# A change to a kernel

A Trainium2 kernel in raw Bass. Each change is traced through the code before it is run; then its result is given, and at the end why.

## The inputs

From the reference program:

~~~python
D_MODEL = 1024
BATCH = 1
SEQ = 512
DEPTH = 1
D_MIX = D_MODEL
ATTN_WIDTH = D_MIX // 2
SSM_WIDTH = D_MIX - ATTN_WIDTH
QK_NOPE_DIM = 128
QK_ROPE_DIM = 64
V_HEAD_DIM = 128
N_ATTN_HEADS = ATTN_WIDTH // V_HEAD_DIM
Q_RANK = D_MODEL // 4
KV_RANK = D_MODEL // 8
ROPE_THETA = 10000.0
Q_BLOCK = 128
SSM_GROUP_CH = 16
SSM_GROUPS = SSM_WIDTH // SSM_GROUP_CH
SSM_STATE = 64
DT_MIN = 1e-3
DT_MAX = 1e-1
EPS = 1e-6
SPLITS = (Q_RANK, KV_RANK, QK_ROPE_DIM, ATTN_WIDTH, SSM_WIDTH, SSM_WIDTH)
D_IN = sum(SPLITS)
DEPTH_2 = 2
HEAD_DIM = 64
N_NSA_HEADS = 8
N_NSA_KV = 2
NSA_GROUP = N_NSA_HEADS // N_NSA_KV
N_FOX_HEADS = 8
MIX_WIDTH = (N_NSA_HEADS + N_FOX_HEADS) * HEAD_DIM
N_BRANCH = 3
CMP_LEN = 32
CMP_STRIDE = 16
CMP_HIDDEN = 256
SEL_BLOCK = 64
SEL_TOPK = 16
WINDOW = 512
SEL_Q_BLOCK = 32
ROPE_THETA_2 = 500000.0
ROPE_DIMS = HEAD_DIM // 4
D_FF = 4 * D_MODEL
NORM_EPS = 1e-6
NEG_INF = -1e30
FORCED_SCORE = 1e4
NSA_Q_COLS = N_NSA_HEADS * HEAD_DIM
def setup_inputs(seed=0):
    out = dict(first_inputs(seed))
    for name, value in second_inputs(seed + 1).items():
        if name != "x":
            out[name + "_2"] = value
    return out
def setup_inputs(seed=0):
    import zlib
    import numpy as np
    out = dict(_drawn_inputs(seed))
    spreads = {}
    factors = {'s5_lam_re': 200.0,
     'b_glu': 8.0,
     'b_nsa_gate_2': 36.326,
     'cmp_pos_k_2': 8.0,
     'cmp_b1_k_2': 64.0,
     'cmp_b2_k_2': 200.0,
     'cmp_b1_v_2': 8.0,
     'cmp_b2_v_2': 6.528,
     's5_lam_im': 24.896,
     's5_log_dt': 26.168,
     's5_b_re': 34.376,
     's5_b_im': 34.432,
     's5_c_re': 34.008,
     's5_c_im': 34.472}
    for name, (base, spread) in spreads.items():
        noise = np.random.default_rng([zlib.crc32(name.encode()), seed]).standard_normal(out[name].shape)
        drawn = base * np.exp(spread * noise) if base else spread * noise
        out[name] = __import__('jax').numpy.asarray(drawn.astype(out[name].dtype))
    for name, factor in factors.items():
        out[name] = (out[name] * factor).astype(out[name].dtype)
    return out
~~~

## The kernel

This version passes the check below. Parts that the changes do not touch are left out, as marked.

~~~python
from contextlib import ExitStack
from collections import namedtuple
import numpy as np
import concourse.bass as bass
from concourse import mybir
F32 = mybir.dt.float32
F32R = mybir.dt.float32r
I32 = mybir.dt.int32
ALU = mybir.AluOpType
ACT = mybir.ActivationFunctionType
AX_X = mybir.AxisListType.X
P = 128
SEQ = 512
D = 1024
T = SEQ // P
KD = D // P
EPS = 1e-6
Q_RANK, KV_RANK, ROPE1 = 256, 128, 64
H1, NOPE, VD = 4, 128, 128
WIDE = 512
G, CH, ST = 32, 16, 64
L = 8
NC = SEQ // L
NQ, GQ = 4, 8
SCALE1 = float(NOPE + ROPE1) ** -0.5
# ... lines 26 to 28 left out
CMP_LEN, CMP_STRIDE, CMP_HID = 32, 16, 256
NCMP = (SEQ - CMP_LEN) // CMP_STRIDE + 1
# ... lines 31 to 39 left out
NS = 8
# ... lines 41 to 47 left out
    half = HD // 4 // 2
# ... lines 49 to 55 left out
def swap_matrix(block, half, sign=1.0):
# ... lines 57 to 62 left out
def constants():
# ... lines 64 to 66 left out
    tok = np.arange(SEQ).reshape(T, P).T
# ... lines 68 to 90 left out
        self.free = []
ONE_SEMS = (
    "par_in par_ps par dt_e par_exp amp "
    "u_ps u_sb uT_ps uT gs_ps gs za_ps za_sq za_rstd zn znT_ps znT ga_ps ga "
# ... lines 95 to 101 stand in the diff
PI2_A = 6.28125
PI2_B = float(np.float32(int((TWO_PI - PI2_A) * 2 ** 22) / 2 ** 22))
# ... lines 104 to 109 left out
def one_units(a, unit, colblock, quad, t_blocks, sem):
# ... lines 111 to 113 left out
    quad("gs", [((0, 512), t_blocks(w, (c_gs, c_gs + 512)))], sem.gs_ps, T)
    quad("za", [((0, 448), t_blocks(w, (c_q, 448)))], sem.za_ps, T)
    quad("ga", [((0, 512), t_blocks(w, (c_ga, c_ga + 512)))], sem.ga_ps, T)
# ... lines 117 to 121 left out
    unit("uq", 4, pieces, sem.rq_ps, 2)
    unit("ukv", 1, [(None, a["w_ukv"][0])], sem.v1_ps, T)
    quad("glu", [((0, 512), t_blocks(a["w_glu"][0], (0, 512)))], sem.glu_ps, T)
    for half in range(2):
        quad(f"wo{half}", [((0, 512), t_blocks(a["w_out"][0], (512 * half, 512 * half + 512)))], sem.out_ps, 6 + 2 * half)
def build(nc, a, out, first=True, second=True):
# ... lines 128 to 140 left out
    with ExitStack() as ctx:
        sem = namedtuple("Semaphores", names)(*[ctx.enter_context(nc.semaphore("s_" + n)) for n in names])
# ... lines 143 to 146 left out
        psum = ctx.enter_context(nc.psum_tensor("ps", [P, 8, 512], F32))
        ps = [psum[:, b, :] for b in range(8)]
        X = sb("X", T, D)
        at_HT = nc.sbuf_base
        HT = sb("HT", KD, SEQ)
        at_WR = nc.sbuf_base
        WR = sb("WR", NS, 1024)
        ident, swap2 = sb("ident", P), sb("swap2", P)
# ... lines 155 to 170 left out
        BIGW = 28672
        at_BIG = nc.sbuf_base
        BIG = sb("BIG", BIGW)
        def parts(name, byte, *free):
            return nc.alloc_sbuf_tensor_at(name, [P, *free], F32R, offset=byte)
        HT_R, WR_R = parts("HT_R", at_HT, KD, SEQ), parts("WR_R", at_WR, NS, 1024)
        def carve(at, *shape):
            n = int(np.prod(shape))
            assert at + n <= BIGW, (at, n)
            v = BIG[:, at:at + n]
            if len(shape) == 2:
                v = v.rearrange("p (a b) -> p a b", b=shape[1])
            if len(shape) == 3:
                v = v.rearrange("p (a b c) -> p a b c", b=shape[1], c=shape[2])
            return v
# ... lines 186 to 190 left out
        Y = carve(8192, T, D)
# ... lines 192 to 203 left out
        HL_MIX = [carve(17408, KD, SEQ), parts("HL_MIX", at_BIG + 4 * 17408, KD, SEQ)]
# ... lines 205 to 213 left out
        R_PRE1, R_QN, R_KVN, R_AO, R_SO = 0, 8, 10, 11, 15
# ... lines 215 to 283 left out
        def block_of(name, pe, width=P):
            return arrived(pe, name).rearrange("p (k c) -> p k c", c=width)
# ... lines 286 to 338 left out
        def product(out_, w, x, start, stop):
            nc.tensor.matmul(out_, w[0], x[0], start=start, stop=False)
            nc.tensor.matmul(out_, w[0], x[1], start=False, stop=False)
            return nc.tensor.matmul(out_, w[1], x[0], start=False, stop=stop)
# ... lines 343 to 373 left out
        def norm_evacuate_one(engine, queue, t, half):
            i = 2 * t + half
            queue.wait_ge(sem.xT, i + 1)
            for k in range(4):
                src = ps[norm_bank(0, t, half)][:, P * k:P * k + P].rearrange("p (c i) -> p i c", i=L)
                dst = HT[:, 4 * half + k, :].rearrange("p (i c) -> p i c", i=L)[:, :, t * (P // L):(t + 1) * (P // L)]
# ... lines 380 to 408 left out
        MIX_ORDER = ((0, 0), (1, 0), (0, 1), (1, 1), (2, 0), (3, 0), (2, 1), (3, 1))
        MLP_ORDER = tuple((t, half) for half in range(2) for t in range(T))
        def in_bank(t, half):
            return 4 * (1 - half) + t
# ... lines 413 to 418 left out
        def post_square(act, w, e, ready):
# ... lines 420 to 425 left out
            nc.scalar.activation(junk2, ps[post_bank(w, t, half)][:], ACT.Square,
                                 accum_out=pss[:, t, half:half + 1]).then_inc(sem.post_sq, 1)
# ... lines 428 to 525 left out
        if first:
            GA, GS = carve(0, T, WIDE), carve(2048, T, WIDE)
            ZT = carve(4096, 4, SEQ)
            YP = carve(6144, T, WIDE)
            ZN = postg[:].rearrange("p (a n) -> p a n", a=2)
# ... lines 531 to 536 left out
            TMP = BIG[:, 17664:17664 + 1152]
# ... lines 538 to 543 left out
            CN = carve(25472, 4, P)
# ... lines 545 to 551 stand in the diff
            LDT = BIG[:, 28176:28240]
            CRE, CIM = BIG[:, 28240:28304], BIG[:, 28304:28368]
            DT_ = BIG[0:CH, 28368:28400]
# ... lines 555 to 561 stand in the diff
            PR1, PT1 = carve(18432, 2, SEQ), carve(19456, 2, SEQ)
# ... lines 563 to 569 stand in the diff
            col = sb("col", 8)
            rows1 = sb("rows1", P, parts=R_NORM)
            swap1, turn = sb("swap1", P), sb("turn", P)
            ass, ams, ars = sb("ass", 2, T), sb("ams", T), sb("ars", 2, T)
        def one_params_dma(act):
            for i, n in enumerate(("s5_lam_re", "s5_lam_im")):
# ... lines 576 to 578 left out
            act.dma_start(LDT, a["s5_log_dt"].rearrange("a d g -> a (d g)").to_broadcast([P, DG])).then_inc(sem.par_in, 16)
            for dst, n in ((col, "c_col"), (swap1, "c_swap1"), (turn, "c_turn")):
                act.dma_start(dst[:], a[n]).then_inc(sem.par_in, 16)
            act.dma_start(DROW, a["s5_d"][0].rearrange("(g h) -> g h", h=CH)).then_inc(sem.par_in, 16)
        def one_bc_dma(act, q):
            if q:
                act.wait_ge(sem.b_bar, q)
                act.wait_ge(sem.cT_ps, q)
            gs_ = slice(GQ * q, GQ * q + GQ)
            for d in range(2):
                re, im = (a[n][0, d, gs_].rearrange("g p h -> p g h") for n in ("s5_b_re", "s5_b_im"))
                for dst, parts in ((B1_, (re, im)), (B2_, (im, re))):
                    for o in range(2):
                        act.dma_start(dst[ST * o:ST * o + ST, GQ * d:GQ * d + GQ, :], parts[o]).then_inc(sem.bc_in, 16)
                re, im = (a[n][0, d, gs_].rearrange("g h p -> (g h) p") for n in ("s5_c_re", "s5_c_im"))
                for order, parts in enumerate(((re, im), (im, re))):
# ... lines 595 to 600 stand in the diff
            pe.wait_ge(sem.hT, 8)
            pe.wait_ge(sem.par_in, N_PAR)
            for i in range(2):
                nc.tensor.transpose(ps[6][:, DG * i:DG * i + DG], LAM[:, i, :], ident[0:DG, 0:DG])
            nc.tensor.transpose(ps[6][0:CH, P:P + G], DROW, ident[0:G, 0:G]).then_inc(sem.par_ps, 1)
            def natural(name, bank, m, width, done, k_from=0, k_to=KD):
                wv = block_of(name, pe, 512)
                for k in range(k_from, k_to):
                    last = nc.tensor.matmul(ps[bank][:, 0:width], HT[:, k, P * m:P * m + P], wv[:, k, 0:width],
                                            start=(k == 0), stop=(k == KD - 1))
# ... lines 611 to 638 stand in the diff
            turn_rows(pe)
            pe.wait_ge(sem.u_sb, T)
            for b in range(4):
                for g in range(8):
                    last = nc.tensor.transpose(ps[b][:, NC * g:NC * g + NC], U8[:, 8 * b + g, :], ident[0:NC, 0:NC])
                last.then_inc(sem.uT_ps, 1)
            pe.wait_ge(sem.par_exp, 1)
            gs(0)
# ... lines 647 to 653 left out
            gs(1, 6, 7)
            s5_pe_taps(pe, 0, 1)
            gs(1, 7, 8)
            s5_pe_minus_i(pe, 0, 1, 0)
            s5_pe_minus_i(pe, 0, 1, 1)
            gs(2)
            s5_pe_outputs(pe, 0)
            s5_pe_front(pe, 1, 0)
# ... lines 662 to 720 stand in the diff
            mix_pe(pe)
        def s5_pe_c(pe, q):
# ... lines 723 to 725 left out
            for j in range(4):
                last = nc.tensor.transpose(ps[5][:, P * j:P * j + P], CN[:, j, :], ident[:])
# ... lines 728 to 795 left out
        def glu_pe(pe):
            pe.wait_ge(sem.ge, 1)
            for m in range(T):
                pe.wait_ge(sem.v1, m + 1)
                for k in range(4):
                    last = nc.tensor.transpose(ps[m][:, P * k:P * k + P], YG[:, m, P * k:P * k + P], ident[:])
                last.then_inc(sem.geT_ps, 1)
            wv = block_of("glu", pe, 512)
            for m in range(T):
                pe.wait_ge(sem.geT, m + 1)
                if m == 0:
                    pe.wait_ge(sem.rq, 2)
                    pe.wait_ge(sem.rope_done, 3)
# ... lines 809 to 814 stand in the diff
            for h in range(H1):
# ... lines 816 to 820 left out
                last.then_inc(sem.qn_ps, 1)
            for r in range(2):
                for k in range(2):
                    c = 768 * k + 512 + P * r
                    last = nc.tensor.matmul(ps[4 + r][:], wq[:, c:c + P], ZT[:, k, :], start=(k == 0), stop=(k == 1))
# ... lines 826 to 864 stand in the diff
                    if w == 0:
# ... lines 866 to 868 left out
                        pe.wait_ge(sem.a_pT, w - 1)
# ... lines 870 to 875 stand in the diff
                    pe.wait_ge(sem.a_pT, w + 1)
                    if m == 0 and h >= 2:
                        pe.wait_ge(sem.a_o, h - 1)
                    for b in range(T):
                        last = nc.tensor.matmul(ps[5 + h % 2][:, P * m:P * m + P], PT1[:, w % 2, P * b:P * b + P],
# ... lines 881 to 909 stand in the diff
        def reduce_angle(x, t1, t2):
            dve_link(TS(t1, x, 1.0 / TWO_PI, ROUND, ALU.mult, ALU.add))
            dve_link(TS(t1, t1, ROUND, None, ALU.subtract))
            for part in (PI2_A, PI2_B, PI2_C):
                dve_link(nc.vector.scalar_tensor_tensor(x, t1, -part, x, ALU.mult, ALU.add))
            dve_link(TS(t1, x, PI_SAFE, -PI_SAFE, ALU.min, ALU.max))
            dve_link(TS(t2, t1, -1.0, None, ALU.mult))
# ... lines 917 to 925 left out
        def one_params(dve):
# ... lines 927 to 936 left out
            dve.wait_ge(sem.trig, 2)
# ... lines 938 to 1048 left out
        def s5_main(dve, q):
# ... lines 1050 to 1071 left out
            for d in range(2):
# ... lines 1073 to 1076 left out
                TT2(flat(SV, d), flat(SV, d), ps[2 + d][:], ALU.subtract).then_inc(sem.turned, 1)
                dve.wait_ge(sem.turned, 4 * q + d + 3)
            nc.vector.tensor_copy(DK[:, 0, 0:1], DK[:, 0, 0:1]).then_inc(sem.state, 1)
        def s5_outputs(act, q):
            for b in range(2):
                act.wait_ge(sem.yT_ps, 2 * q + b + 1)
                src = ps[4 - 2 * b][0:NC, :].rearrange("p (g m i n) -> p i m g n", g=4, m=T, i=2)
                for i in range(2):
                    c = CH * (GQ * q + 4 * b)
                    dst = YP[NC * i:NC * i + NC, :, c:c + 4 * CH].rearrange("p m (g n) -> p m g n", g=4)
                    last = nc.scalar.activation(dst, src[:, i, :, :, :], ACT.Copy)
                last.then_inc(sem.yp, 1)
        def one_dve(dve):
# ... lines 1090 to 1100 left out
            for q in range(NQ):
                s5_main(dve, q)
                if q + 1 < NQ:
# ... lines 1104 to 1124 stand in the diff
            for m in range(T):
                dve.wait_ge(sem.glu_ps, m + 1)
                if m >= 2:
                    dve.wait_ge(sem.glu_y, m - 1)
                TT2(GTMP[:, m % 2, :], ps[4 + m][:], BGLU, ALU.add).then_inc(sem.glu_x, 1)
# ... lines 1130 to 1139 stand in the diff
                    if u >= 4:
                        dve.wait_ge(sem.a_exp, u - 3)
                    nc.vector.tensor_reduce(mn[:, u % 4:u % 4 + 1], ps[u % 3][:], AX_X, ALU.min).then_inc(sem.a_min, 1)
                z = u - 2
                if 0 <= z < NU1:
                    dve.wait_ge(sem.a_pT_ps, z + 1)
# ... lines 1146 to 1151 stand in the diff
                    dve.wait_ge(sem.a_exp, z + 1)
                    r = rg[:, h % 3, 0:4]
                    dve_link(nc.vector.reciprocal(r, rs[:, 4 * h:4 * h + 4]))
# ... lines 1155 to 1175 stand in the diff
            dve.wait_ge(sem.glu_s, m + 1)
            TT2(YG[:, m, :], YG[:, m, :], GTMP[:, m % 2, :], ALU.mult).then_inc(sem.glu_y, 1)
        def one_act(act, post_gain):
# ... lines 1179 to 1186 left out
            for k in range(NK):
                nc.scalar.activation(EA[:, k, :], ER, ACT.Exp, scale=float(k)).then_inc(sem.amp, 1)
            act.wait_ge(sem.par_exp, 2)
            nc.scalar.activation(SN, T1, ACT.Sin).then_inc(sem.trig, 1)
            nc.scalar.activation(CS_, T2, ACT.Sin).then_inc(sem.trig, 1)
            for m in range(T):
                act.wait_ge(sem.u_ps, m + 1)
                for i in range(2):
                    dst = U8[:, :, CH * (2 * m + i):CH * (2 * m + i) + CH]
# ... lines 1196 to 1229 left out
            def outputs(q):
                act.wait_ge(sem.y_ps, q + 1)
# ... lines 1232 to 1244 stand in the diff
                nc.scalar.activation(JUNK_Z[:, 0:128], src[:, 256:384], ACT.Square, accum_out=zss[:, 1:2]).then_inc(sem.za_sq, 1)
                act.wait_ge(sem.za_sq, m + 1)
                if m >= 2:
                    act.wait_ge(sem.znT_ps, m - 1)
                nc.scalar.activation(z[:, 384:448], src[:, 384:448], ACT.Copy)
                nc.scalar.activation(z[:, 448:512], src[:, 384:448], ACT.Copy)
                act.wait_ge(sem.za_rstd, m + 1)
                nc.scalar.activation(z[:, 0:256], src[:, 0:256], ACT.Copy, scale=zrs[:, m, 0:1])
# ... lines 1253 to 1259 stand in the diff
                last.then_inc(sem.znT, 1)
            turned_c(0)
            for b in range(4):
                act.wait_ge(sem.uT_ps, b + 1)
                nc.scalar.activation(UT[:, 8 * b:8 * b + 8, :], ps[b][:].rearrange("p (g c) -> p g c", g=8), ACT.Copy).then_inc(sem.uT, 1)
            weights_turned(0, 0)
            gs(0)
# ... lines 1267 to 1270 left out
            gs(1)
            toeplitz(0)
            gs(2)
            outputs(0)
            weights_turned(1, 0)
            turned_c(1)
# ... lines 1277 to 1355 stand in the diff
        def one_pool(pool):
            for t in range(T):
                norm_rstd(pool, 0, t)
            def za(m):
                pool.wait_ge(sem.za_sq, m + 1)
                pool_link(nc.gpsimd.tensor_scalar(zms[:, 0:1], zss[:, 0:1], 1.0 / Q_RANK, EPS, ALU.mult, ALU.add))
                pool_link(nc.gpsimd.tensor_scalar(zms[:, 1:2], zss[:, 1:2], 1.0 / KV_RANK, EPS, ALU.mult, ALU.add))
                nc.gpsimd.tensor_tensor(zrs[:, m, :], zms, neghalf[:, 0:2], ALU.pow).then_inc(sem.za_rstd, 1)
            for m in range(T):
                za(m)
            for o in range(2):
                for m in range(T):
                    pool.wait_ge(sem.mixer_sq, T * o + m + 1)
                    pool_link(nc.gpsimd.tensor_scalar(ams[:, m:m + 1], ass[:, o, m:m + 1], 1.0 / WIDE, EPS, ALU.mult, ALU.add))
                    nc.gpsimd.tensor_tensor(ars[:, o, m:m + 1], ams[:, m:m + 1], neghalf[:, 0:1], ALU.pow).then_inc(sem.mixer_rstd, 1)
# ... lines 1371 to 1377 left out
        def q_of(kind, h, t):
            tok = slice(P * t, P * t + P)
# ... lines 1380 to 1394 left out
        def two_pe(pe, l):
# ... lines 1396 to 1406 left out
            def natural(n, t, name, width):
                bank_free(n)
                for k in range(KD):
                    w = split(pe, l, (0 if name == "n1" else 12) + k // 2)
                    if name != "n1":
                        w = [v.rearrange("p (k c) -> p k c", c=512) for v in w]
                    x = [v[:, k, P * t:P * t + P] for v in (HT_R, HL_IN[1])]
                    last = product(proj_bank(n)[:, 0:width], x, [v[:, k % 2, :] for v in w], k == 0, k == KD - 1)
                last.then_inc(sem.proj, 1)
# ... lines 1416 to 1425 left out
            def hidden(i):
# ... lines 1427 to 1429 left out
                wv = block_of(f"w1{'kv'[i]}_{l}", pe, CMP_HID)
# ... lines 1431 to 1777 left out
        def two_dve(dve, l):
# ... lines 1779 to 1891 left out
            def mixed_rows(group):
                dve.wait_ge(sem.o_ps, NU2 * l + last_unit(group) + 1)
                dst, src = HL_MIX[0][:, group, :], o_bank(group)[:]
# ... lines 1895 to 1949 left out
        def add_outputs(dve, l, g, half, tiles):
            if g:
                dve.wait_ge(sem.mlp_sum, mlp_count(l, g - 1, half))
            for t in tiles:
                dve.wait_ge(sem.down, down_count(l, g, half, t if (g, half) == LAST_HALF else FG // 2 - 1))
                bank, y = ps[down_bank(g, half) + t][:], Y[:, t, 512 * half:512 * half + 512]
# ... lines 1956 to 2034 left out
        vectors1, vectors2 = [], []
# ... lines 2036 to 2043 left out
        small = [(swap2[:], a["c_swap2"]), (tri[:], a["c_tri"]), (cos2[:], a["c_cos2"]), (sin2[:], a["c_sin2"]),
                 (cmask[:], a["c_cmask"].rearrange("p (t n) -> p t n", t=T)), (valid[:], a["c_valid"])]
        for l in range(DEPTH):
            small += [(gbias[:, l, :], a["b_nsa_gate_2"][l:l + 1, :].to_broadcast([P, NGATE])),
                      (b2v[:, l, :], a["cmp_b2_v_2"][l:l + 1, :].to_broadcast([P, HD])),
                      (w2k[:, l, :, 0:HD], a["cmp_w2_k_2"][l].rearrange("(j p) d -> p j d", p=P)),
                      (w2k[:, l, :, HD:P], a["cmp_w2_k_2"][l].rearrange("(j p) d -> p j d", p=P)),
                      (w2v[:, l, :, :], a["cmp_w2_v_2"][l].rearrange("(j p) d -> p j d", p=P))]
        N_ROWS1, N_SMALL = 16 * len(vectors1), 16 * len(small)
        N_ROWS = N_ROWS1 + 16 * (len(vectors2) + 3)
        def turn_rows(pe):
            pe.wait_ge(sem.rows_in, N_ROWS)
            nc.tensor.transpose(ps[4][:, 0:ROWS], rows[:], ident[:]).then_inc(sem.cols_ps, 1)
        def copy_cols(dve):
# ... lines 2058 to 2064 left out
        def load_small(queue):
            queue.wait_ge(sem.rows_in, N_ROWS1)
# ... lines 2067 to 2071 left out
            for dst, src in small:
                queue.dma_start(dst, src).then_inc(sem.small_in, 16)
        block = ctx.enter_context(nc.Block())
        @block.sync
        def _(sp):
            for t in range(T):
                sp.dma_start(X[:, t, :], a["x"][P * t:P * t + P, :]).then_inc(x_in[t], 16)
            if first:
                one_params_dma(sp)
            for u in units:
# ... lines 2082 to 2091 stand in the diff
                for where, src in u.pieces:
                    dst = slots(u)
                    if where is not None:
                        width = 512 if u.slots == 4 else P
                    if where is not None and where[0] == "q":
                        _, c, h, n = where
                        dst = dst[:, c:c + h * n].rearrange("p (h n) -> p h n", h=h)
                    elif where is not None:
                        dst = dst.rearrange("p (k c) -> p k c", c=width)[:, 0:src.shape[1], where[0]:where[0] + where[1]]
                    elif len(src.shape) == 3:
                        dst = dst.rearrange("p (k c) -> p k c", c=src.shape[2])[:, 0:src.shape[1], :]
                    else:
                        dst = dst[:, 0:src.shape[1]]
                    sp.dma_start(dst, src).then_inc(wring[u.slot], 16)
            sp.wait_ge(sem.out_done, 16 * T)
# ... lines 2107 to 2194 left out
~~~

## The check

Each version is built for the chip and then run in the instruction-level simulator with its race detector on. The run must end, and the outputs must be finite and agree with the reference within bounds. A version can fail by a data race, a semaphore race, a deadlock, NaN or inf, wrong values, a read of memory that it has not written, or a refusal by the build. The simulator fills memory that was never written with NaN and refuses most reads of bytes that still belong to an earlier tile. The race detector takes semaphore waits and drains, with what follows from them, as order. Queue order serves between TensorE's matmuls and transposes, except in the row-tile case below; on another engine it does not order a compute instruction's write after an earlier compute instruction's read, whatever the distance. It also counts as data races, when nothing orders them, two engines on one PSUM bank and 32-partition quadrant, reads included; two matmuls from different row tiles of one tiling mode into one bank and quadrant; and two Pool instructions in which different Q7 cores both read or both write the same 16 partitions, the cores being counted from each operand's start partition. A wait on an engine's compute instruction covers its earlier compute instructions. Most reads of SBUF or PSUM bytes last written under another tensor's name are refused, padding included.

## Change 1, to the kernel above

~~~diff
--- before.py
+++ after.py
@@ -95,7 +95,7 @@
     "pos_in angle trig rope_ps rope_done "
     "bc_in cT_ps cT b_bar m1 m1T_ps w1T m3 tap_ps tap_sb taps toep st_ps st_sb turn_ps turned state y_ps y_sb yT_ps yp "
     "ge geT_ps geT glu_ps glu_x glu_s glu_y mixer_sq mixer_rstd ssm_o "
-    "qn_ps qn rq_ps rq kn_ps kn v1_ps v1 "
+    "qn_ps score_hi rq_ps rq kn_ps score_lo v1_ps v1 "
     "a_s_ps a_min a_exp a_pT_ps a_pT a_o_ps a_o at_o "
     "m1ix_ps m1ix").split()
 TWO_PI = 2 * np.pi
@@ -545,7 +545,6 @@
             AR, AI = carve(25984, NK, DG), carve(26560, NK, DG)
             WP = BIG[:, 27136:27136 + 2 * 6 * DG].rearrange("p (a n g) -> p a n g", a=2, n=6)
             YS = BIG[:, 8192:8192 + 512]
-            TMP_P = BIG[:, 8704:8704 + 512]
             LAM = BIG[0:DG, 27904:28160].rearrange("p (a n) -> p a n", a=2)
             DROW = BIG[0:G, 28160:28176]
             PA = BIG[:, 19840:22144].rearrange("p (n g) -> p n g", g=DG)
@@ -555,7 +554,11 @@
             DK = BIG[0:CH, 28400:28528].rearrange("p (g n) -> p g n", g=GQ)
             DECAY = BIG[:, 28528:28592]
             zss, zms, zrs = BIG[:, 28592:28594], BIG[:, 28594:28596], BIG[:, 28596:28604].rearrange("p (t n) -> p t n", n=2)
-            QN, KN = carve(8192, H1, SEQ), carve(10240, H1, SEQ)
+            QN_R, KN_R = parts("QN_R", at_BIG + 4 * 8192, H1, SEQ), parts("KN_R", at_BIG + 4 * 10240, H1, SEQ)
+            QN_LO, KN_LO01, KN_LO23 = HT_R[:, 0:H1, :], parts("KN_LO01", at_BIG + 4 * 4096, 2, SEQ), parts("KN_LO23", at_BIG + 4 * 7168, 2, SEQ)
+            KN_LO = KN_LO01[:, 0, :], KN_LO01[:, 1, :], KN_LO23[:, 0, :], KN_LO23[:, 1, :]
+            QS = parts("QS", at_BIG + 4 * 26112, H1, SEQ)
+            KR_HL = parts("KR_HL", at_BIG + 4 * 6144, 2, SEQ)
             QR, V1 = carve(12288, 2, SEQ), carve(13312, T, WIDE)
             COS1, SIN1 = BIG[:, 15360:15872], BIG[:, 15872:16384]
             O1 = carve(16384, T, WIDE)
@@ -563,7 +566,7 @@
             YG, GT_ = carve(20480, T, WIDE), carve(22528, 4, SEQ)
             GTMP, BGLU = carve(24576, 2, WIDE), BIG[:, 25600:26112]
             ANG, ROT = carve(26112, 2, SEQ), carve(27136, 2, SEQ)
-            POS = BIG[:, 24576:25088].bitcast(I32)
+            POS = BIG[:, 8704:8704 + 512].bitcast(I32)
             JUNK1 = BIG[:, 28160:28672]
             KRT = ZT[:, 3, :]
             JUNK_Z = hidr[:].rearrange("p a b c d -> p (a b c d)")[:, 0:256]
@@ -595,6 +598,7 @@
                     for o in range(2):
                         act.dma_start(CN[:, 2 * order + d, ST * o:ST * o + ST], parts[o]).then_inc(sem.bc_in, 16)
         N_BC, N_PAR = 16 * 2 * 8, 16 * 9
+        BANK_GS, BANK_ZA, BANK_GA = (6, 7, 6, 6), (6, 7, 7, 6), (7, 6, 7, 6)
         def one_pe(pe):
             for t in range(T):
                 norm_transpose(pe, 0, t)
@@ -611,28 +615,24 @@
                 if k_to == KD:
                     last.then_inc(done, 1)
             def gs(m, k_from=0, k_to=KD):
-                if m >= 2 and k_from == 0:
-                    pe.wait_ge(sem.gs, m - 1)
-                natural("gs", 6 + m % 2, m, 512, sem.gs_ps, k_from, k_to)
+                if k_from == 0 and m == 2:
+                    pe.wait_ge(sem.gs, 1)
+                if k_from == 0 and m == 3:
+                    pe.wait_ge(sem.znT, 1)
+                natural("gs", BANK_GS[m], m, 512, sem.gs_ps, k_from, k_to)
             def za(m, k_from=0, k_to=KD):
                 if k_from == 0:
-                    if m < 2:
-                        pe.wait_ge(sem.gs, m + 3)
-                    else:
-                        pe.wait_ge(sem.znT, m - 1)
-                natural("za", 6 + m % 2, m, 448, sem.za_ps, k_from, k_to)
+                    pe.wait_ge(*((sem.gs, 3), (sem.gs, 2), (sem.znT, 2), (sem.gs, 4))[m])
+                natural("za", BANK_ZA[m], m, 448, sem.za_ps, k_from, k_to)
             def zT(m):
                 pe.wait_ge(sem.zn, m + 1)
                 for k in range(4):
-                    last = nc.tensor.transpose(ps[6 + m % 2][:, P * k:P * k + P], ZN[:, m % 2, P * k:P * k + P], ident[:])
+                    last = nc.tensor.transpose(ps[BANK_ZA[m]][:, P * k:P * k + P], ZN[:, m % 2, P * k:P * k + P], ident[:])
                 last.then_inc(sem.znT_ps, 1)
             def ga(m, k_from=0, k_to=KD):
                 if k_from == 0:
-                    if m < 2:
-                        pe.wait_ge(sem.znT, m + 3)
-                    else:
-                        pe.wait_ge(sem.ga, m - 1)
-                natural("ga", 6 + m % 2, m, 512, sem.ga_ps, k_from, k_to)
+                    pe.wait_ge(*((sem.znT, 3), (sem.znT, 4), (sem.ga, 1), (sem.ga, 2))[m])
+                natural("ga", BANK_GA[m], m, 512, sem.ga_ps, k_from, k_to)
             for m in range(T):
                 natural("u", m, m, 512, sem.u_ps)
             s5_pe_c(pe, 0)
@@ -662,59 +662,61 @@
             s5_pe_c(pe, 1)
             s5_pe_front(pe, 1, 1)
             s5_pe_turn(pe, 0)
-            gs(3, 0, 2)
+            za(0, 0, 4)
             s5_pe_states(pe, 1)
-            gs(3, 2, 8)
-            za(0, 0, 4)
+            za(0, 4, 8)
+            za(1, 0, 4)
             s5_pe_taps(pe, 1, 0)
-            za(0, 4, 5)
+            za(1, 4, 5)
             s5_pe_taps(pe, 1, 1)
-            za(0, 5, 6)
+            zT(0)
+            za(1, 5, 6)
             s5_pe_minus_i(pe, 1, 1, 0)
             s5_pe_minus_i(pe, 1, 1, 1)
-            za(0, 6, 8)
-            za(1, 0, 6)
+            za(1, 6, 8)
+            gs(3, 0, 6)
             s5_pe_outputs(pe, 1)
             s5_pe_front(pe, 2, 0)
             s5_pe_c(pe, 2)
             s5_pe_front(pe, 2, 1)
             s5_pe_turn(pe, 1)
-            za(1, 6, 8)
-            zT(0)
+            gs(3, 6, 8)
+            zT(1)
+            za(2, 0, 2)
             s5_pe_states(pe, 2)
-            za(2)
-            zT(1)
-            za(3, 0, 1)
+            za(2, 2, 8)
+            za(3, 0, 2)
             s5_pe_taps(pe, 2, 0)
-            za(3, 1, 2)
+            za(3, 2, 3)
             s5_pe_taps(pe, 2, 1)
-            za(3, 2, 3)
+            zT(2)
+            za(3, 3, 4)
             s5_pe_minus_i(pe, 2, 1, 0)
             s5_pe_minus_i(pe, 2, 1, 1)
-            za(3, 3, 8)
-            zT(2)
-            ga(0, 0, 2)
+            za(3, 4, 8)
+            ga(0, 0, 4)
             s5_pe_outputs(pe, 2)
             s5_pe_front(pe, 3, 0)
             s5_pe_c(pe, 3)
             s5_pe_front(pe, 3, 1)
             s5_pe_turn(pe, 2)
-            ga(0, 2, 4)
+            ga(0, 4, 8)
             zT(3)
             s5_pe_states(pe, 3)
-            ga(0, 4, 8)
-            ga(1, 0, 6)
+            ga(1)
+            ga(2, 0, 2)
             s5_pe_taps(pe, 3, 0)
-            ga(1, 6, 7)
+            ga(2, 2, 3)
             s5_pe_taps(pe, 3, 1)
-            ga(1, 7, 8)
+            ga(2, 3, 4)
             s5_pe_minus_i(pe, 3, 1, 0)
             s5_pe_minus_i(pe, 3, 1, 1)
-            ga(2)
+            ga(2, 4, 8)
+            ga(3, 0, 4)
             s5_pe_outputs(pe, 3)
-            ga(3, 0, 2)
+            ga(3, 4, 6)
             s5_pe_turn(pe, 3)
-            ga(3, 2, 8)
+            ga(3, 6, 8)
             latent_pe(pe)
             glu_pe(pe)
             attention_pe(pe)
@@ -809,6 +811,7 @@
                 for k in range(4):
                     last = nc.tensor.matmul(ps[4 + m][:], GT_[:, k, P * m:P * m + P], wv[:, k, :], start=(k == 0), stop=(k == 3))
                 last.then_inc(sem.glu_ps, 1)
+        ROPE_BANK = (6, 7, 4)
         def latent_pe(pe):
             wq = arrived(pe, "uq")
             pe.wait_ge(sem.turned, 4 * NQ)
@@ -826,39 +829,36 @@
                 last.then_inc(sem.rq_ps, 1)
             wk = arrived(pe, "ukv")
             for h in range(H1):
-                pe.wait_ge(sem.qn, h + 1)
+                pe.wait_ge(sem.score_lo, h + 1)
                 nc.tensor.matmul(ps[h][:], wk[:, 256 * h:256 * h + P], ZT[:, 2, :], start=True, stop=True).then_inc(sem.kn_ps, 1)
             for r in range(3):
-                b = 6 + r % 2
                 if r == 0:
                     pe.wait_ge(sem.ga, T)
                 else:
                     pe.wait_ge(sem.rq, r)
-                if r == 2:
-                    pe.wait_ge(sem.rope_done, 1)
-                nc.tensor.matmul(ps[b][:], swap1[:], KRT if r == 0 else QR[:, r - 1, :], start=True, stop=True)\
+                nc.tensor.matmul(ps[ROPE_BANK[r]][:], swap1[:], KRT if r == 0 else QR[:, r - 1, :], start=True, stop=True)\
                     .then_inc(sem.rope_ps, 1)
             wvv = wk.rearrange("p (h c) -> p h c", h=H1)[:, :, NOPE:NOPE + VD]
             for m in range(T):
-                pe.wait_ge(sem.kn, m + 1)
+                pe.wait_ge(sem.score_lo, H1 + m + 1)
                 nc.tensor.matmul(ps[m][:], ZT[:, 2, P * m:P * m + P], wvv, start=True, stop=True).then_inc(sem.v1_ps, 1)
         NU1 = H1 * T
+        SSM_TURN, SSM_COPY = (9, 11, 13, 15), (10, 12, 14, 16)
+        AT_BANK = (2, 3, 7, 6)
         def attention_pe(pe):
             pe.wait_ge(sem.geT, T)
             pe.wait_ge(sem.v1, T)
-            pe.wait_ge(sem.rope_done, 3)
-            pe.wait_ge(sem.rq, 2)
-            pe.wait_ge(sem.qn, H1)
-            pe.wait_ge(sem.kn, H1)
+            pe.wait_ge(sem.score_lo, 2 * H1 + 1 + H1)
             for u in range(NU1 + 4):
                 if u < NU1:
                     h, m = u // T, u % T
                     if u >= 3:
                         pe.wait_ge(sem.a_exp, u - 2)
                     tok = slice(P * m, P * m + P)
-                    nc.tensor.matmul(ps[u % 3][:], QN[:, h, tok], KN[:, h, :], start=True, stop=False)
+                    product(ps[u % 3][:], [QN_R[:, h, tok], QN_LO[:, h, tok]], [KN_R[:, h, :], KN_LO[h]], True, False)
                     o = 64 * (h % 2)
-                    nc.tensor.matmul(ps[u % 3][:], QR[o:o + 64, h // 2, tok], KRT[o:o + 64, :], start=False, stop=True)\
+                    nc.tensor.matmul(ps[u % 3][:], QS[:, h, tok], KR_HL[:, 0, :], start=False, stop=False)
+                    nc.tensor.matmul(ps[u % 3][:], QS[o:o + 64, h, tok], KR_HL[o:o + 64, 1, :], start=False, stop=True)\
                         .then_inc(sem.a_s_ps, 1)
                 w = u - 2
                 if 0 <= w < NU1:
@@ -870,6 +870,14 @@
                     for b in range(T):
                         last = nc.tensor.transpose(ps[3 + w % 2][:, P * b:P * b + P], PR1[:, w % 2, P * b:P * b + P], ident[:])
                     last.then_inc(sem.a_pT_ps, 1)
+                if u in SSM_TURN:
+                    m = SSM_TURN.index(u)
+                    pe.wait_ge(sem.ssm_o, m + 1)
+                    if m:
+                        pe.wait_ge(sem.m1ix, m)
+                    for k in range(4):
+                        last = nc.tensor.transpose(ps[7][:, P * k:P * k + P], YG[:, m, P * k:P * k + P], ident[:])
+                    last.then_inc(sem.m1ix_ps, 1)
                 w = u - 3
                 if 0 <= w < NU1:
                     h, m = w // T, w % T
@@ -881,29 +889,32 @@
                                                 V1[:, b, P * h:P * h + P], start=(b == 0), stop=(b == T - 1))
                     last.then_inc(sem.a_o_ps, 1)
         def mix_pe(pe):
-            for i in range(8):
-                m = i % 4
-                if i < 4:
-                    pe.wait_ge(sem.ssm_o, m + 1)
-                    src = YG[:, m, :]
-                else:
-                    pe.wait_ge(sem.at_o, m + 1)
-                    src = O1[:, m, :]
-                if i == 0:
-                    pe.wait_ge(sem.a_o, H1)
+            def half_product(e, k0):
+                t, half = MIX_ORDER[e]
+                wv = block_of(f"wo{half}", pe, 512)
+                for k in range(k0, k0 + 4):
+                    last = nc.tensor.matmul(ps[in_bank(t, half)][:], HT[:, k, P * t:P * t + P], wv[:, k, :],
+                                            start=(k == 4), stop=(k == 3))
+                return last
+            pe.wait_ge(sem.m1ix, 4)
+            half_product(0, 4)
+            pe.wait_ge(sem.a_o, H1 - 1)
+            half_product(1, 4)
+            for m in range(T):
+                pe.wait_ge(sem.at_o, m + 1)
                 for k in range(4):
-                    last = nc.tensor.transpose(ps[i][:, P * k:P * k + P], src[:, P * k:P * k + P], ident[:])
+                    last = nc.tensor.transpose(ps[AT_BANK[m]][:, P * k:P * k + P], O1[:, m, P * k:P * k + P], ident[:])
                 last.then_inc(sem.m1ix_ps, 1)
+            half_product(2, 4)
+            half_product(3, 4)
             pe.wait_ge(sem.m1ix, 8)
-            for e, (t, half) in enumerate(MIX_ORDER):
-                wv = block_of(f"wo{half}", pe, 512)
-                for k in range(KD):
-                    last = nc.tensor.matmul(ps[in_bank(t, half)][:], HT[:, k, P * t:P * t + P], wv[:, k, :],
-                                            start=(k == 0), stop=(k == KD - 1))
-                last.then_inc(sem.out_ps, 1)
-                if e == 4:
+            for e in range(8):
+                if e >= 4:
+                    half_product(e, 4)
+                half_product(e, 0).then_inc(sem.out_ps, 1)
+                if e == 5:
                     norm_transpose(pe, 1, 0)
-                if e == 5:
+                if e == 6:
                     norm_transpose(pe, 1, 1)
         TT2 = nc.vector.tensor_tensor
         TS = nc.vector.tensor_scalar
@@ -1104,21 +1115,41 @@
                     s5_weights(dve, q + 1)
                     s5_phases(dve, q + 1)
                     s5_taps_basis(dve, q + 1)
-            dve.wait_ge(sem.pos_in, 32)
+            dve.wait_ge(sem.small_in, N_SMALL + 16)
             ang = ANG[:, 0, :]
             dve_link(nc.vector.tensor_copy(ANG[:, 1, :].rearrange("p (i c) -> p i c", i=L), POS.rearrange("p (c i) -> p i c", i=L)))
             dve_link(TS(ang, ANG[:, 1, :], col[:, 0:1], None, ALU.mult))
             reduce_angle(ang, ROT[:, 0, :], ROT[:, 1, :]).then_inc(sem.angle, 1)
+            for h in range(H1):
+                dve.wait_ge(sem.score_hi, h + 1)
+                nc.vector.scalar_tensor_tensor(QN_LO[:, h, :], ps[h][:], -SCALE1, QN_R[:, h, :].bitcast(F32), ALU.mult, ALU.subtract)\
+                    .then_inc(sem.score_lo, 1)
             dve.wait_ge(sem.trig, 4)
             TS(SIN1, SIN1, col[:, 1:2], None, ALU.mult).then_inc(sem.angle, 1)
             dve.wait_ge(sem.angle, 2)
+            for h in range(H1):
+                dve.wait_ge(sem.score_hi, H1 + h + 1)
+                TT2(KN_LO[h], ps[h][:], KN_R[:, h, :].bitcast(F32), ALU.subtract).then_inc(sem.score_lo, 1)
+            def rope_lo(r):
+                if r == 0:
+                    dve.wait_ge(sem.score_hi, 2 * H1 + 1)
+                    TT2(KR_HL[:, 1, :], KRT, KR_HL[:, 0, :].bitcast(F32), ALU.subtract).then_inc(sem.score_lo, 1)
+                    return
+                for i in range(2):
+                    h, half, other = 2 * r - 2 + i, slice(64 * i, 64 * i + 64), slice(64 - 64 * i, 128 - 64 * i)
+                    dve.wait_ge(sem.score_hi, 2 * H1 + 2 + h)
+                    TT2(QS[other, h, :], QR[half, r - 1, :], QS[half, h, :].bitcast(F32), ALU.subtract).then_inc(sem.score_lo, 1)
             for r in range(3):
                 raw = KRT if r == 0 else QR[:, r - 1, :]
-                b = 6 + r % 2
+                b = ROPE_BANK[r]
                 dve.wait_ge(sem.rope_ps, r + 1)
                 TT2(ROT[:, r % 2, :], raw, COS1, ALU.mult)
                 dve_link(TT2(ps[b][:], ps[b][:], SIN1, ALU.mult))
                 TT2(raw, ROT[:, r % 2, :], ps[b][:], ALU.add).then_inc(sem.rope_done, 1)
+                if r == 2:
+                    rope_lo(0)
+                    rope_lo(1)
+            rope_lo(2)
             for m in range(T):
                 dve.wait_ge(sem.geT_ps, m + 1)
                 nc.vector.tensor_copy(GT_[:, :, P * m:P * m + P], ps[m][:].rearrange("p (k n) -> p k n", k=4)).then_inc(sem.geT, 1)
@@ -1130,10 +1161,6 @@
                 if m >= 1:
                     glu_gate(dve, m - 1)
             glu_gate(dve, T - 1)
-            for m in range(T):
-                dve.wait_ge(sem.mixer_rstd, m + 1)
-                nc.vector.scalar_tensor_tensor(YG[:, m, :], YG[:, m, :], ars[:, 0, m:m + 1], GS[:, m, :], ALU.mult, ALU.mult)\
-                    .then_inc(sem.ssm_o, 1)
             for u in range(NU1 + 4):
                 if u < NU1:
                     dve.wait_ge(sem.a_s_ps, u + 1)
@@ -1146,6 +1173,13 @@
                     if z >= 2:
                         dve.wait_ge(sem.a_o_ps, z - 1)
                     nc.vector.tensor_copy(PT1[:, z % 2, :], ps[3 + z % 2][:]).then_inc(sem.a_pT, 1)
+                if 4 <= u < 4 + T:
+                    m = u - 4
+                    dve.wait_ge(sem.mixer_rstd, m + 1)
+                    nc.vector.scalar_tensor_tensor(YG[:, m, :], YG[:, m, :], ars[:, 0, m:m + 1], GS[:, m, :], ALU.mult, ALU.mult)\
+                        .then_inc(sem.ssm_o, 1)
+                if u in SSM_COPY:
+                    mix1_copy(dve, SSM_COPY.index(u), 7, R_SO, 4)
                 z = u - 4
                 if z >= 0 and z % 4 == 3:
                     h = z // 4
@@ -1155,21 +1189,21 @@
                     dve.wait_ge(sem.a_o_ps, z + 1)
                     for m in range(T):
                         last = TS(O1[:, m, P * h:P * h + P], ps[5 + h % 2][:, P * m:P * m + P], r[:, m:m + 1], None, ALU.mult)
-                    last.then_inc(sem.a_o, 1)
-            for m in range(T):
-                mix1_copy(dve, m, m, R_SO, 4)
+                        if m == T - 1 or h == H1 - 1:
+                            last.then_inc(sem.a_o, 1)
             for m in range(T):
                 dve.wait_ge(sem.mixer_rstd, T + m + 1)
                 nc.vector.scalar_tensor_tensor(O1[:, m, :], O1[:, m, :], ars[:, 1, m:m + 1], GA[:, m, :], ALU.mult, ALU.mult)\
                     .then_inc(sem.at_o, 1)
             for m in range(T):
-                mix1_copy(dve, 4 + m, m, R_AO, 0)
+                mix1_copy(dve, 4 + m, AT_BANK[m], R_AO, 0)
             mix_to_norm_dve(dve, 0, HL_IN, lambda i: None)
-        def mix1_copy(dve, i, m, row, k0):
+        def mix1_copy(dve, i, bank, row, k0):
+            m = i % T
             dve.wait_ge(sem.m1ix_ps, i + 1)
             dst = HT[:, k0:k0 + 4, :].rearrange("p k (c i) -> p k i c", i=L)[:, :, 2 * m:2 * m + 2, :]
             for k in range(4):
-                last = TS(dst[:, k, :, :], ps[i][:, P * k:P * k + P].rearrange("p (i c) -> p i c", i=2),
+                last = TS(dst[:, k, :, :], ps[bank][:, P * k:P * k + P].rearrange("p (i c) -> p i c", i=2),
                           cols[:, row + k:row + k + 1], None, ALU.mult)
             last.then_inc(sem.m1ix, 1)
         def glu_gate(dve, m):
@@ -1232,13 +1266,13 @@
                 nc.scalar.activation(YS, ps[5][:], ACT.Copy).then_inc(sem.y_sb, 1)
             def gs(m):
                 act.wait_ge(sem.gs_ps, m + 1)
-                nc.scalar.activation(GS[:, m, :], ps[6 + m % 2][:], ACT.Silu).then_inc(sem.gs, 1)
+                nc.scalar.activation(GS[:, m, :], ps[BANK_GS[m]][:], ACT.Silu).then_inc(sem.gs, 1)
             def ga(m):
                 act.wait_ge(sem.ga_ps, m + 1)
-                nc.scalar.activation(GA[:, m, :], ps[6 + m % 2][:], ACT.Silu).then_inc(sem.ga, 1)
+                nc.scalar.activation(GA[:, m, :], ps[BANK_GA[m]][:], ACT.Silu).then_inc(sem.ga, 1)
             def za(m):
                 act.wait_ge(sem.za_ps, m + 1)
-                src, z = ps[6 + m % 2], ZN[:, m % 2, :]
+                src, z = ps[BANK_ZA[m]], ZN[:, m % 2, :]
                 if m:
                     act.wait_ge(sem.za_rstd, m)
                 act_link(nc.scalar.activation(JUNK_Z[:, 0:256], src[:, 0:256], ACT.Square, accum_out=zss[:, 0:1]))
@@ -1253,7 +1287,7 @@
                 nc.scalar.activation(z[:, 256:384], src[:, 256:384], ACT.Copy, scale=zrs[:, m, 1:2]).then_inc(sem.zn, 1)
             def zT(m):
                 act.wait_ge(sem.znT_ps, m + 1)
-                src = ps[6 + m % 2]
+                src = ps[BANK_ZA[m]]
                 for k in range(4):
                     last = nc.scalar.activation(ZT[:, k, P * m:P * m + P], src[:, P * k:P * k + P], ACT.Copy,
                                                 scale=cols[:, R_QN + k:R_QN + k + 1] if k < 3 else 1.0)
@@ -1277,79 +1311,90 @@
             weights_turned(1, 1)
             s5_outputs(act, 0)
             states_out(1)
-            gs(3)
+            za(0)
             taps_out(1, 0)
             taps_out(1, 1)
+            zT(0)
             toeplitz(1)
-            za(0)
+            za(1)
             outputs(1)
             weights_turned(2, 0)
             turned_c(2)
             weights_turned(2, 1)
             s5_outputs(act, 1)
-            za(1)
-            zT(0)
+            gs(3)
+            zT(1)
             states_out(2)
             za(2)
-            zT(1)
             taps_out(2, 0)
             taps_out(2, 1)
+            zT(2)
             toeplitz(2)
             za(3)
-            zT(2)
             outputs(2)
             weights_turned(3, 0)
             turned_c(3)
             weights_turned(3, 1)
             s5_outputs(act, 2)
+            ga(0)
             zT(3)
             states_out(3)
-            ga(0)
             post_gain(0, a["post_norm_g"])
+            ga(1)
             taps_out(3, 0)
             taps_out(3, 1)
             toeplitz(3)
-            ga(1)
             ga(2)
             outputs(3)
             s5_outputs(act, 3)
             ga(3)
             act.wait_ge(sem.state, 3 * NQ)
-            act.dma_start(POS, a["positions"].to_broadcast([P, SEQ])).then_inc(sem.pos_in, 16)
             act.dma_start(BGLU, a["b_glu"].to_broadcast([P, WIDE])).then_inc(sem.pos_in, 16)
+            act.wait_ge(sem.angle, 1)
+            nc.scalar.activation(SIN1, ROT[:, 0, :], ACT.Sin).then_inc(sem.trig, 1)
+            nc.scalar.activation(COS1, ROT[:, 1, :], ACT.Sin).then_inc(sem.trig, 1)
             act.wait_ge(sem.yp, 2 * NQ)
             nc.scalar.activation(YG, YP, ACT.Gelu_apprx_tanh).then_inc(sem.ge, 1)
             for h in range(H1):
                 act.wait_ge(sem.qn_ps, h + 1)
-                nc.scalar.activation(QN[:, h, :], ps[h][:], ACT.Copy, scale=-SCALE1).then_inc(sem.qn, 1)
+                nc.scalar.activation(QN_R[:, h, :], ps[h][:], ACT.Copy, scale=-SCALE1).then_inc(sem.score_hi, 1)
             for r in range(2):
                 act.wait_ge(sem.rq_ps, r + 1)
                 nc.scalar.activation(QR[:, r, :], ps[4 + r][:], ACT.Copy, scale=-SCALE1).then_inc(sem.rq, 1)
-            act.wait_ge(sem.angle, 1)
-            nc.scalar.activation(SIN1, ROT[:, 0, :], ACT.Sin).then_inc(sem.trig, 1)
-            nc.scalar.activation(COS1, ROT[:, 1, :], ACT.Sin).then_inc(sem.trig, 1)
             for h in range(H1):
                 act.wait_ge(sem.kn_ps, h + 1)
-                nc.scalar.activation(KN[:, h, :], ps[h][:], ACT.Copy).then_inc(sem.kn, 1)
+                nc.scalar.activation(KN_R[:, h, :], ps[h][:], ACT.Copy).then_inc(sem.score_hi, 1)
+            def rope_hi(r):
+                act.wait_ge(sem.rope_done, r + 1)
+                if r == 0:
+                    nc.scalar.activation(KR_HL[:, 0, :], KRT, ACT.Copy).then_inc(sem.score_hi, 1)
+                    return
+                for i in range(2):
+                    half = slice(64 * i, 64 * i + 64)
+                    nc.scalar.activation(QS[half, 2 * r - 2 + i, :], QR[half, r - 1, :], ACT.Copy).then_inc(sem.score_hi, 1)
+            rope_hi(0)
+            rope_hi(1)
             for m in range(T):
                 act.wait_ge(sem.v1_ps, m + 1)
                 nc.scalar.activation(V1[:, m, :], ps[m][:], ACT.Copy).then_inc(sem.v1, 1)
+            rope_hi(2)
             for m in range(T):
                 act.wait_ge(sem.glu_x, m + 1)
                 nc.scalar.activation(GTMP[:, m % 2, :], GTMP[:, m % 2, :], ACT.Sigmoid).then_inc(sem.glu_s, 1)
-            for m in range(T):
-                act.wait_ge(sem.glu_y, m + 1)
-                if m:
-                    act.wait_ge(sem.mixer_sq, m)
-                nc.scalar.activation(JUNK1, YG[:, m, :], ACT.Square, accum_out=ass[:, 0, m:m + 1]).then_inc(sem.mixer_sq, 1)
             for u in range(NU1):
                 act.wait_ge(sem.a_min, u + 1)
                 if u >= 2:
                     act.wait_ge(sem.a_pT_ps, u - 1)
                 nc.scalar.activation(PR1[:, u % 2, :], ps[u % 3][:], ACT.Exp, bias=mn[:, u % 4:u % 4 + 1], scale=-1.0,
                                      accum_out=rs[:, u:u + 1]).then_inc(sem.a_exp, 1)
+                if 1 <= u <= T:
+                    m = u - 1
+                    act.wait_ge(sem.glu_y, m + 1)
+                    if m:
+                        act.wait_ge(sem.mixer_sq, m)
+                    nc.scalar.activation(JUNK1, YG[:, m, :], ACT.Square, accum_out=ass[:, 0, m:m + 1]).then_inc(sem.mixer_sq, 1)
             for m in range(T):
-                act.wait_ge(sem.a_o, H1)
+                act.wait_ge(sem.a_o, H1 + m)
                 act.wait_ge(sem.mixer_sq, T + m)
                 nc.scalar.activation(JUNK1, O1[:, m, :], ACT.Square, accum_out=ass[:, 1, m:m + 1]).then_inc(sem.mixer_sq, 1)
             mix_to_norm_act(act, 0, mixed(0), HL_IN, lambda i: split_hi(act, 0, i))
@@ -2082,10 +2127,11 @@
                 if u.name == "za":
                     one_bc_dma(sp, 0)
                     load_small(sp)
+                    sp.dma_start(POS, a["positions"].to_broadcast([P, SEQ])).then_inc(sem.small_in, 16)
+                    one_bc_dma(sp, 1)
                 if u.name == "ga":
-                    one_bc_dma(sp, 1)
+                    one_bc_dma(sp, 2)
                 if u.name == "uq":
-                    one_bc_dma(sp, 2)
                     one_bc_dma(sp, 3)
                 for s, n in u.free:
                     sp.wait_ge(s, n)
~~~

### Trace

1. The diff in order.
 - Semaphores `qn`, `kn` become `score_hi`, `score_lo`.
 - `TMP_P` goes. `QN_R`, `KN_R`, `QN_LO`, `KN_LO01/23`, `QS`, `KR_HL` come in. `POS` moves from word 24576 to 8704.
 - `BANK_GS/ZA/GA` alter banks 6 and 7 and their waits, and the gs/za/zT/ga pieces are reordered.
 - `latent_pe` uses `ROPE_BANK`, and its waits move to `score_lo`.
 - `attention_pe` scores from split operands, and the SSM transposes go into bank 7 inside the loop.
 - `mix_pe` is cut into half products.
 - DVE: `pos_in` 32 becomes `small_in` N_SMALL + 16. Residual writes are added, the SSM scaling and copies move into the attention loop, and `a_o` is counted up to 7.
 - ScalarE: reordered evacuations, sines before the Gelu, `rope_hi`, and squares inside the exp loop. The `POS` load leaves this queue.
 - SP: `POS` is loaded on `small_in`, and the `one_bc_dma` calls 1 and 2 come earlier.

2. Bank rotation. The bank 6 users are gs0, za0, gs2, gs3, za3, ga1, ga3. gs2 waits gs 1, za0 waits gs 3, gs3 waits znT 1 (which empties za0), za3 waits gs 4, ga1 waits znT 4, ga3 waits ga 2. Bank 7 takes gs1, za1, za2, ga0, ga2: za1 waits gs 2, za2 waits znT 2, ga0 waits znT 3, ga2 waits ga 1. In the new PE order za0 comes after gs2, and gs3 after za1. ScalarE emits za(0), zT(0), za(1), gs(3), zT(1) in that order, so its counts agree with the indices. Each reuse follows the evacuation of the same bank.

3. Are the new split tensors laid over live bytes? `KN_LO01` covers words 4096 to 5120, which are ZT rows 0 and 1, and ZT rows 2 and 3 stay. DVE writes it after `score_hi` 5 and up, which follows `kn_ps`; PE issues that after the query products that read rows 0 and 1. `KR_HL` (6144 to 7168) and `KN_LO23` (7168 to 8192) lie in `YP`, whose last reader is the Gelu on ScalarE. `score_hi` comes after the Gelu, and `rope_done` returns that order to ScalarE through DVE. `QN_LO` lies over HT rows 0 to 3, last read by ga; ga's completion on PE precedes `qn_ps`. These overlaps are ordered.

4. `QS` covers 26112 to 28160, which is `ANG` and then `ROT`. `rope_hi(1)` writes heads 0 and 1, words 26112 to 27136, all `ANG`. Heads 2 and 3 cover `ROT` and are written after `rope_done` 3, when the last ROT read is past. Both partition halves of each head are written: the high part by ScalarE on `half`, the low part by DVE on `other`. The DVE inputs `QR[half]` and `QS[half]` start in the same quadrant.

5. Counts. `score_hi` is 4 (queries), 8 (keys), 9 (KR), 13 (QS). `rope_lo` waits 9, then 10 and 11, then 12 and 13. `score_lo` is 4 + 4 + 1 + 4 = 13, and `attention_pe` waits 2·4 + 1 + 4 = 13. For r = 2, DVE increments `rope_done` to 3 before `rope_lo(0)`, and ScalarE's `rope_hi(0)` and `rope_hi(1)` need only 1 and 2, so no cycle forms there.

6. SSM path in attention. ScalarE squares m at u = 1..4, after `glu_y`, all of which DVE finishes before its loop. DVE scales at u = 4..7. PE transposes at u = 9, 11, 13, 15 and DVE copies at 10, 12, 14, 16; PE's turn at 11 waits `m1ix` 1, met in DVE's trip 10. For that trip DVE needs `a_s_ps` 11, which PE issues at u = 10 after `a_exp` 8. That closes. `a_o` ends at 3 + 4 = 7, and ScalarE waits H1 + m, up to 7.

7. `small_in` and POS. The SP queue issues the POS load after `load_small`, on the same semaphore, and DVE waits for the full sum N_SMALL + 16, so POS has landed before DVE reads it. Can a later wait for N_SMALL alone be met by a different set? Those waits stand in left-out lines; work that depends on first-half DVE results comes after this full wait.

8. What did the removed `dve.wait_ge(sem.pos_in, 32)` cover? The old ScalarE queue issued two loads, `POS` and `BGLU`, each adding 16 to `pos_in`. So 32 meant that both had landed. The new queue keeps only `act.dma_start(BGLU, a["b_glu"].to_broadcast([P, WIDE])).then_inc(sem.pos_in, 16)`. The new DVE wait names `small_in`, which BGLU does not increment.

9. Does any other wait order BGLU before its reader? The reader is `TT2(GTMP[:, m % 2, :], ps[4 + m][:], BGLU, ALU.add)` on DVE. First trip: `glu_ps` 1 only. m = 2: `glu_ps` 3 and `glu_y` 1. m = 3: `glu_ps` 4 and `glu_y` 2. `glu_ps` comes from PE, whose `glu_pe` waits are `ge`, `v1`, `geT`, `rq` or their renamed kin, `rope_done`, and the `wring` wait for the `glu` weights behind `block_of`. None of these is `pos_in`. Does `score_hi` or `trig` from ScalarE cover the load, being issued after it on that queue? They show only that the DMA was issued. The Trainium skill's DMA page says that a DMA's data has landed only once its full completion increment has arrived, and that any wait happens on a sequencer. No printed line waits on `pos_in` any more.

10. Is the access a conflict in memory? BGLU is words 25600 to 26112, written by DMA over 128 partitions and read by DVE in all four trips. The write and the read meet with no semaphore order between them, whatever the simulated time between them. The bytes lie partly under the old `CN` (25472 to 25984) in the same tensor BIG, so part of them has been written before under that name.

11. Forecast. The rotation, overlays, counts and attention interleaving close. The BGLU load has lost its only printed wait, and that holds on every schedule, so the race detector should report the DMA write against the DVE read of BGLU. In timing the load would likely land early, so wrong values or NaN are less likely as the first sign.

Verdict before the run: it fails with a data race (chance of passing: 5 in 100).

### Result

The version failed with a data race.

~~~text
RaceCondition: Single-core race (core 0)
READ(BIG) without proper synchronization with prior op WRITE(BIG) that updates s_pos_in to 16, but this READ only waited on s_pos_in >= 0. The prior op is SDMA packets on HWDGE queue of Activation (qActDynamicHW) engines 0,1,2,3,4,5,6,7,8,9,10,11,12,13,14,15 (#39 on engine 0).
Prior Instruction I-2091 : ACT DMACopy wait:S[s_state]>=12 out=[dt.float32@BIG_set+25600:[[28672, 128], [1, 512]]] in=[dt.float32@in_b_glu_set:[[0, 128], [1, 512]]] queue=qActDynamicHW mode=Copy oob_is_err=True cce_op=AluOpType.bypass single_packet=False ant_dge_precooked=True  update:S[s_pos_in]+=16
Current Instruction I-14060 : DVE TensorTensor wait:S[s_glu_ps]>=1 out=[dt.float32@BIG_set+24576:[[28672, 128], [1, 512]]] in=[dt.float32@ps_set+2048:[[4096, 128], [1, 512]], dt.float32@BIG_set+25600:[[28672, 128], [1, 512]]] op=AluOpType.add  update:S[s_glu_x]++1
~~~

## Trying a fix

Steps 8 and 9 found this fault. The prior I-2091 is the BGLU load, words 25600 to 26112, which raises `s_pos_in` to 16; the current I-14060 is the first GLU add on DVE, whose own wait is `s_glu_ps` 1. A DVE wait for `pos_in` 16 is owed before it.

~~~diff
--- before.py
+++ after.py
@@ -1154,4 +1154,5 @@
                 dve.wait_ge(sem.geT_ps, m + 1)
                 nc.vector.tensor_copy(GT_[:, :, P * m:P * m + P], ps[m][:].rearrange("p (k n) -> p k n", k=4)).then_inc(sem.geT, 1)
+            dve.wait_ge(sem.pos_in, 16)
             for m in range(T):
                 dve.wait_ge(sem.glu_ps, m + 1)
~~~

BGLU is now the only printed load on `pos_in`, so 16 means its full increment, and one wait before the loop covers all four adds. The load needs only `state` 12, which DVE has already given, so no cycle forms. The risk lies behind the first fault: the attention interleaving, the half products and the left-out waits on `small_in` or the later banks. The printed counts and bank reuses there close. Chance of passing: 88 in 100.

The patched version passed the check.

The pass confirms that `pos_in` 16 orders the BGLU load before the gate's adds; the patched version was not run on a chip. The try counts only printed loads on `pos_in`; the message bears out that no left-out load raises it earlier, since it has the BGLU load raise `s_pos_in` to 16. The patch cures the fault and gives up no part of the change. The forecast's "The load needs only `state` 12" is false: the load also stands behind earlier ScalarE work such as `ga(3)`, which waits `ga_ps` 4. No cycle follows, since DVE has already waited `trig` 4, raised after the load is issued.

## Why change 1 failed

The deciding rule is in the Trainium skill's DMA page: only the full increment means that the data landed. Before the change DVE's `dve.wait_ge(sem.pos_in, 32)` covered both loads, although it stands before the angle work and far from the bias add. A chip is exposed too: a late load lets the add read older `BIG` bytes there. How often that would happen was not measured.

The trace in hindsight. The forecast before the first run was right. Step 8 decided it, by asking what the removed wait of 32 had covered, and step 9 closed it by going through the add loop's waits. It left out `glu_ps` 2 and the `glu_s` waits in `glu_gate`, which show no landing of the load either.

Recounted: `score_lo` 4 + 4 + 1 + 4 = 13, `a_o` 3 + 4 = 7, `CN` ending at 25472 + 512 = 25984.

Step 7 rested on left-out lines when it placed waits for `N_SMALL` alone after the full wait. The patched version leaves `N_SMALL` and the wait for `N_SMALL + 16` as they were and passed, so the check found no race there; the left-out waits themselves stay unseen. The order claims of step 6 could not be settled by a run that stopped at the BGLU pair. The patched version leaves those lines as they are and passed the check.

To carry over. When one of two loads that share a semaphore is moved to another semaphore and the joint wait goes with it, find the wait that still covers the load left behind before its first reader, even if that reader is far below the removed wait.
